# mLSTM stage: the per-head transposed readout (`turn`) is split into halves and issued from inside the next head's key/value projection loop

A Trainium2 kernel in Tile, reviewed for correctness before it was run.

## The reference

~~~python
import jax
import jax.numpy as jnp
from jax import lax
import numpy as np
D_MODEL = 1024
BATCH = 1
SEQ = 1024
DEPTH = 1
GRID_W = 64
CTX_LEN = 256
ATT_HEADS = 16
ATT_KV_HEADS = 4
ATT_HEAD_DIM = 64
ATT_GROUP = ATT_HEADS // ATT_KV_HEADS
WINDOW = 128
ATT_BLOCK = 128
ROPE_BASE = 10000.0
ATT_SCALE = ATT_HEAD_DIM ** -0.5
ML_HEADS = 4
ML_QK_DIM = 128
ML_V_DIM = 256
ML_CHUNK = 128
D_FF = 2816
CONV_W = 3
EPS = 1e-6
NEG_INF = -1e30
ATT_Q_W = ATT_HEADS * ATT_HEAD_DIM
ATT_KV_W = ATT_KV_HEADS * ATT_HEAD_DIM
ML_QK_W = ML_HEADS * ML_QK_DIM
ML_V_W = ML_HEADS * ML_V_DIM
ML_GATE_W = 2 * 2 * ML_HEADS
IN_SPLITS = (ATT_Q_W, ATT_KV_W, ATT_KV_W, ML_QK_W, ML_QK_W, ML_V_W, ML_V_W, ML_GATE_W, D_MODEL, D_MODEL)
IN_W = ATT_Q_W + 2 * ATT_KV_W + 2 * ML_QK_W + 2 * ML_V_W + ML_GATE_W + 2 * D_MODEL
kernel_name = "hybrid_mlstm_swa_dit_layer"
def rms_norm(x, w):
    xf = x.astype(jnp.float32)
    y = xf * lax.rsqrt(jnp.mean(xf * xf, axis=-1, keepdims=True) + EPS)
    return (y * w.astype(jnp.float32)).astype(x.dtype)
def modulate(h, shift, scale):
    return h * (1 + scale[:, None, :]) + shift[:, None, :]
def heads(a, n_heads, head_dim):
    return a.reshape(a.shape[0], a.shape[1], n_heads, head_dim)
def split_in_proj(p):
    parts, start = [], 0
    for width in IN_SPLITS:
        parts.append(p[..., start:start + width])
        start += width
    return parts
def axial_rope(rows):
    row = jnp.repeat(jnp.arange(rows, dtype=jnp.float32), GRID_W)
    col = jnp.tile(jnp.arange(GRID_W, dtype=jnp.float32), rows)
    n_freq = ATT_HEAD_DIM // 4
    inv_freq = ROPE_BASE ** (-jnp.arange(n_freq, dtype=jnp.float32) / n_freq)
    ang = jnp.concatenate([row[:, None] * inv_freq, col[:, None] * inv_freq], axis=-1)
    return jnp.cos(ang)[:, None, :], jnp.sin(ang)[:, None, :]
def apply_rope(x, cos, sin):
    xf = x.astype(jnp.float32)
    half = x.shape[-1] // 2
    x1, x2 = xf[..., :half], xf[..., half:]
    return jnp.concatenate([x1 * cos - x2 * sin, x1 * sin + x2 * cos], axis=-1).astype(x.dtype)
def windowed_gqa(q, k, v, k_ctx, v_ctx, sink):
    B, L, H, dh = q.shape
    T = ATT_BLOCK
    nb = L // T
    C = k_ctx.shape[1]
    qb = q.reshape(B, nb, T, ATT_KV_HEADS, ATT_GROUP, dh).swapaxes(0, 1)
    def band(a):
        ap = jnp.pad(a, ((0, 0), (T, T), (0, 0), (0, 0))).reshape(B, nb + 2, T, ATT_KV_HEADS, dh)
        w = jnp.concatenate([ap[:, :-2], ap[:, 1:-1], ap[:, 2:]], axis=2)
        return w.swapaxes(0, 1)
    kb, vb = band(k), band(v)
    sink_b = jnp.broadcast_to(sink.astype(jnp.float32).reshape(1, ATT_KV_HEADS, ATT_GROUP, 1, 1),
                              (B, ATT_KV_HEADS, ATT_GROUP, T, 1))
    key_off = jnp.arange(3 * T) - T
    rel = key_off[None, :] - jnp.arange(T)[:, None]
    def one_block(args):
        blk, qblk, kblk, vblk = args
        k_abs = blk * T + key_off
        valid = (jnp.abs(rel) <= WINDOW) & ((k_abs >= 0) & (k_abs < L))[None, :]
        s_lat = jnp.einsum('btkgd,bskd->bkgts', qblk, kblk).astype(jnp.float32) * ATT_SCALE
        s_lat = jnp.where(valid, s_lat, NEG_INF)
        s_ctx = jnp.einsum('btkgd,bskd->bkgts', qblk, k_ctx).astype(jnp.float32) * ATT_SCALE
        p = jax.nn.softmax(jnp.concatenate([s_lat, s_ctx, sink_b], axis=-1), axis=-1).astype(v.dtype)
        return (jnp.einsum('bkgts,bskd->btkgd', p[..., :3 * T], vblk)
                + jnp.einsum('bkgts,bskd->btkgd', p[..., 3 * T:3 * T + C], v_ctx))
    o = lax.map(one_block, (jnp.arange(nb), qb, kb, vb))
    return o.swapaxes(0, 1).reshape(B, L, H * dh)
def context_gqa(q_ctx, k_ctx, v_ctx, sink):
    B, C, H, dh = q_ctx.shape
    qg = q_ctx.reshape(B, C, ATT_KV_HEADS, ATT_GROUP, dh)
    s = jnp.einsum('btkgd,bskd->bkgts', qg, k_ctx).astype(jnp.float32) * ATT_SCALE
    sink_b = jnp.broadcast_to(sink.astype(jnp.float32).reshape(1, ATT_KV_HEADS, ATT_GROUP, 1, 1),
                              (B, ATT_KV_HEADS, ATT_GROUP, C, 1))
    p = jax.nn.softmax(jnp.concatenate([s, sink_b], axis=-1), axis=-1).astype(v_ctx.dtype)
    return jnp.einsum('bkgts,bskd->btkgd', p[..., :C], v_ctx).reshape(B, C, H * dh)
def mlstm_chunkwise(q, k, v, i_pre, f_pre, state):
    B, L, H, dqk = q.shape
    dv = v.shape[-1]
    T = ML_CHUNK
    nc = L // T
    def chunks(a):
        return a.astype(jnp.float32).reshape(B, nc, T, *a.shape[2:]).swapaxes(0, 1)
    qs, vs = chunks(q), chunks(v)
    ks = chunks(k) * (dqk ** -0.5)
    i_s = chunks(i_pre)
    lf_s = jax.nn.log_sigmoid(chunks(f_pre))
    tril = jnp.tril(jnp.ones((T, T), dtype=bool))
    def step(carry, xs):
        Cm, n, m = carry
        qc, kc, vc, ic, lfc = xs
        b = jnp.cumsum(lfc, axis=1).transpose(0, 2, 1)
        ih = ic.transpose(0, 2, 1)
        dmat = jnp.where(tril, b[..., :, None] - b[..., None, :] + ih[..., None, :], -jnp.inf)
        inter = b + m[..., None]
        m_t = jnp.maximum(inter, dmat.max(axis=-1))
        s = jnp.einsum('bthd,bshd->bhts', qc, kc) * jnp.exp(dmat - m_t[..., None])
        w_inter = jnp.exp(inter - m_t)
        num = (jnp.einsum('bhts,bshv->bthv', s, vc)
               + jnp.einsum('bthd,bhdv->bthv', qc, Cm) * w_inter.transpose(0, 2, 1)[..., None])
        nq = s.sum(axis=-1) + w_inter * jnp.einsum('bthd,bhd->bht', qc, n)
        den = jnp.maximum(jnp.abs(nq), jnp.exp(-m_t))
        h = num / den.transpose(0, 2, 1)[..., None]
        b_last = b[..., -1]
        a = b_last[..., None] - b + ih
        m_new = jnp.maximum(b_last + m, a.max(axis=-1))
        wk = jnp.exp(a - m_new[..., None]).transpose(0, 2, 1)[..., None]
        decay = jnp.exp(b_last + m - m_new)
        C_new = decay[..., None, None] * Cm + jnp.einsum('bshd,bshv->bhdv', kc * wk, vc)
        n_new = decay[..., None] * n + jnp.einsum('bshd->bhd', kc * wk)
        return (C_new, n_new, m_new), h
    state, hs = lax.scan(step, state, (qs, ks, vs, i_s, lf_s))
    return hs.swapaxes(0, 1).reshape(B, L, H, dv), state
def mlstm_bidirectional(q, k, v, g, q_c, k_c, v_c, g_c):
    B = q.shape[0]
    init = (jnp.zeros((B, ML_HEADS, ML_QK_DIM, ML_V_DIM), jnp.float32),
            jnp.zeros((B, ML_HEADS, ML_QK_DIM), jnp.float32),
            jnp.zeros((B, ML_HEADS), jnp.float32))
    def fl(a):
        return jnp.flip(a, axis=1)
    hc_f, st_f = mlstm_chunkwise(q_c, k_c, v_c, g_c[:, :, 0, 0], g_c[:, :, 0, 1], init)
    hc_b, st_b = mlstm_chunkwise(fl(q_c), fl(k_c), fl(v_c), fl(g_c[:, :, 1, 0]), fl(g_c[:, :, 1, 1]), init)
    h_f, _ = mlstm_chunkwise(q, k, v, g[:, :, 0, 0], g[:, :, 0, 1], st_f)
    h_b, _ = mlstm_chunkwise(fl(q), fl(k), fl(v), fl(g[:, :, 1, 0]), fl(g[:, :, 1, 1]), st_b)
    return h_f + fl(h_b), hc_f + fl(hc_b)
def mlstm_readout(h_tilde, o_pre, norm_w):
    B, L = h_tilde.shape[:2]
    hn = rms_norm(h_tilde, norm_w.reshape(ML_HEADS, ML_V_DIM)).reshape(B, L, ML_V_W)
    return hn.astype(o_pre.dtype) * jax.nn.sigmoid(o_pre)
def merge_branches(att, ml, ga_pre, gm_pre, w_branch_att, w_branch_ml, w_out):
    y = jax.nn.sigmoid(ga_pre) * (att @ w_branch_att) + jax.nn.sigmoid(gm_pre) * (ml @ w_branch_ml)
    return y @ w_out
def conv_ffn(h, w_up, conv_w, conv_b, w_down):
    L = h.shape[1]
    u = h @ w_up
    r = CONV_W // 2
    up = jnp.pad(u, ((0, 0), (r, r), (0, 0)))
    acc = conv_b
    for j in range(CONV_W):
        acc = acc + up[:, j:j + L] * conv_w[j]
    a, g = jnp.split(acc, 2, axis=-1)
    return (jax.nn.silu(g) * a) @ w_down
def setup_inputs(seed: int = 0) -> dict:
    key = jax.random.key(seed)
    ks = jax.random.split(key, 24)
    f32 = jnp.float32
    def nrm(k, shape, scale):
        return jax.random.normal(k, shape, f32) * scale
    gate_offset = jnp.array([0.0, 3.0], f32).reshape(1, 1, 2, 1)
    return {
        "x": nrm(ks[0], (BATCH, SEQ, D_MODEL), 1.0),
        "c": nrm(ks[1], (BATCH, D_MODEL), 1.0),
        "ctx": nrm(ks[2], (BATCH, CTX_LEN, D_MODEL), 1.0),
        "c_ctx": nrm(ks[3], (D_MODEL,), 1.0),
        "w_mod": nrm(ks[4], (DEPTH, D_MODEL, 6 * D_MODEL), 0.5 * D_MODEL ** -0.5),
        "b_mod": nrm(ks[5], (DEPTH, 6 * D_MODEL), 0.02),
        "norm1_w": 1.0 + nrm(ks[6], (DEPTH, D_MODEL), 0.02),
        "w_in": nrm(ks[7], (DEPTH, D_MODEL, IN_W), D_MODEL ** -0.5),
        "q_norm_w": 1.0 + nrm(ks[8], (DEPTH, ATT_HEAD_DIM), 0.02),
        "k_norm_w": 1.0 + nrm(ks[9], (DEPTH, ATT_HEAD_DIM), 0.02),
        "attn_sink": nrm(ks[10], (DEPTH, ATT_HEADS), 0.5),
        "ml_gate_b": gate_offset + nrm(ks[11], (DEPTH, 2, 2, ML_HEADS), 0.3),
        "ml_norm_w": 1.0 + nrm(ks[12], (DEPTH, ML_V_W), 0.02),
        "w_branch_att": nrm(ks[13], (DEPTH, ATT_Q_W, D_MODEL), ATT_Q_W ** -0.5),
        "w_branch_ml": nrm(ks[14], (DEPTH, ML_V_W, D_MODEL), ML_V_W ** -0.5),
        "w_out": nrm(ks[15], (DEPTH, D_MODEL, D_MODEL), D_MODEL ** -0.5),
        "norm2_w": 1.0 + nrm(ks[16], (DEPTH, D_MODEL), 0.02),
        "w_up": nrm(ks[17], (DEPTH, D_MODEL, 2 * D_FF), D_MODEL ** -0.5),
        "conv_w": nrm(ks[18], (DEPTH, CONV_W, 2 * D_FF), CONV_W ** -0.5),
        "conv_b": nrm(ks[19], (DEPTH, 2 * D_FF), 0.02),
        "w_down": nrm(ks[20], (DEPTH, D_FF, D_MODEL), D_FF ** -0.5),
    }
def reference(x, c, ctx, c_ctx, w_mod, b_mod, norm1_w, w_in, q_norm_w, k_norm_w, attn_sink,
              ml_gate_b, ml_norm_w, w_branch_att, w_branch_ml, w_out, norm2_w, w_up, conv_w, conv_b, w_down):
    B, L, _ = x.shape
    C = ctx.shape[1]
    rows = L // GRID_W
    cos, sin = axial_rope(rows)
    for l in range(DEPTH):
        mod = jax.nn.silu(c) @ w_mod[l] + b_mod[l]
        mod_c = jax.nn.silu(c_ctx)[None, :] @ w_mod[l] + b_mod[l]
        sh1, sc1, g1, sh2, sc2, g2 = jnp.split(mod, 6, axis=-1)
        sh1c, sc1c, g1c, sh2c, sc2c, g2c = jnp.split(mod_c, 6, axis=-1)
        h = modulate(rms_norm(x, norm1_w[l]), sh1, sc1)
        hc = modulate(rms_norm(ctx, norm1_w[l]), sh1c, sc1c)
        aq, ak, av, mq, mk, mv, mo, mg, ga, gm = split_in_proj(h @ w_in[l])
        aqc, akc, avc, mqc, mkc, mvc, moc, mgc, gac, gmc = split_in_proj(hc @ w_in[l])
        q = apply_rope(rms_norm(heads(aq, ATT_HEADS, ATT_HEAD_DIM), q_norm_w[l]), cos, sin)
        k = apply_rope(rms_norm(heads(ak, ATT_KV_HEADS, ATT_HEAD_DIM), k_norm_w[l]), cos, sin)
        v = heads(av, ATT_KV_HEADS, ATT_HEAD_DIM)
        k_ctx = rms_norm(heads(akc, ATT_KV_HEADS, ATT_HEAD_DIM), k_norm_w[l])
        v_ctx = heads(avc, ATT_KV_HEADS, ATT_HEAD_DIM)
        att = windowed_gqa(q, k, v, k_ctx, v_ctx, attn_sink[l])
        gates = mg.reshape(B, L, 2, 2, ML_HEADS) + ml_gate_b[l]
        gates_c = mgc.reshape(B, C, 2, 2, ML_HEADS) + ml_gate_b[l]
        ht, ht_c = mlstm_bidirectional(
            heads(mq, ML_HEADS, ML_QK_DIM), heads(mk, ML_HEADS, ML_QK_DIM), heads(mv, ML_HEADS, ML_V_DIM), gates,
            heads(mqc, ML_HEADS, ML_QK_DIM), heads(mkc, ML_HEADS, ML_QK_DIM), heads(mvc, ML_HEADS, ML_V_DIM), gates_c)
        ml = mlstm_readout(ht, mo, ml_norm_w[l])
        y = merge_branches(att, ml, ga, gm, w_branch_att[l], w_branch_ml[l], w_out[l])
        x_mid = x + g1[:, None, :] * y
        if l < DEPTH - 1:
            q_c = rms_norm(heads(aqc, ATT_HEADS, ATT_HEAD_DIM), q_norm_w[l])
            att_c = context_gqa(q_c, k_ctx, v_ctx, attn_sink[l])
            ml_c = mlstm_readout(ht_c, moc, ml_norm_w[l])
            y_c = merge_branches(att_c, ml_c, gac, gmc, w_branch_att[l], w_branch_ml[l], w_out[l])
            ctx = ctx + g1c[:, None, :] * y_c
            ctx = ctx + g2c[:, None, :] * conv_ffn(modulate(rms_norm(ctx, norm2_w[l]), sh2c, sc2c),
                                                   w_up[l], conv_w[l], conv_b[l], w_down[l])
        x = x_mid + g2[:, None, :] * conv_ffn(modulate(rms_norm(x_mid, norm2_w[l]), sh2, sc2),
                                              w_up[l], conv_w[l], conv_b[l], w_down[l])
    return x
_drawn_inputs = setup_inputs
def setup_inputs(seed=0):
    import zlib
    import numpy as np
    out = dict(_drawn_inputs(seed))
    spreads = {}
    factors = {'ctx': 4.151,
     'b_mod': 2.872,
     'norm1_w': 8.0,
     'q_norm_w': 8.0,
     'k_norm_w': 8.0,
     'attn_sink': 8.0,
     'ml_norm_w': 33.067,
     'norm2_w': 8.0,
     'conv_b': 8.0}
    for name, (base, spread) in spreads.items():
        noise = np.random.default_rng([zlib.crc32(name.encode()), seed]).standard_normal(out[name].shape)
        drawn = base * np.exp(spread * noise) if base else spread * noise
        out[name] = jnp.asarray(drawn.astype(out[name].dtype))
    for name, factor in factors.items():
        out[name] = (out[name] * factor).astype(out[name].dtype)
    return out
~~~

## The kernel before

This version passed the check below.

Parts that the change does not touch are left out, as marked.

~~~python
import math
from contextlib import ExitStack, nullcontext
import concourse.bass as bass
import concourse.tile as tile
from concourse import mybir
from concourse._compat import with_exitstack
F32 = mybir.dt.float32
F32R = mybir.dt.float32r
AF = mybir.ActivationFunctionType
ALU = mybir.AluOpType
AX = mybir.AxisListType
PSUM = bass.MemoryType.PSUM
DRAM = bass.MemoryType.DRAM
P = 128
D = 1024
L = 1024
NCTX = 256
NT = NCTX + L
KT = D // P
NB = L // P
NCB = NCTX // P
NBLK = NT // P
HD = 64
NKV = 4
GRP = 4
MLH = 4
DQK = 128
DV = 256
DVA = 258
DFF = 2816
NFC = DFF // P
EPS = 1e-6
NEG = -1e30
# ... lines 34 to 41 left out
class Weights:
    def __init__(self, nc, tc, ctx, width, bufs, raw_bufs, name):
# ... lines 44 to 47 left out
        self.rp = ctx.enter_context(tc.tile_pool(name=f"{name}_raw", bufs=raw_bufs, reuse_waits="tile"))
        self.hp = ctx.enter_context(tc.tile_pool(name=f"{name}_h", bufs=bufs, reuse_waits="tile"))
        self.lp = ctx.enter_context(tc.tile_pool(name=f"{name}_l", bufs=bufs, reuse_waits="tile"))
    def pair(self, src, n, block=None):
# ... lines 52 to 54 left out
        if block is None:
            raw = self.rp.tile([P, 2, self.W], F32, tag="raw", name=f"{self.name}r{i}")[:, :, :n]
        else:
            raw = block(f"{self.name}b{i}")[:, : 2 * n].rearrange("p (k c) -> p k c", k=2)
        nc.sync.dma_start(raw, src)
        h, lo = self.halves(i, n)
        self.last = copy_act(nc, h, raw)
        self.rest = nc.vector.tensor_tensor(lo, raw, h.bitcast(F32), op=ALU.subtract)
        return h, lo
    def halves(self, i, n):
        h = self.hp.tile([P, 2, self.W], F32R, tag="h", name=f"{self.name}h{i}")[:, :, :n]
        lo = self.lp.tile([P, 2, self.W], F32R, tag="l", name=f"{self.name}l{i}")[:, :, :n]
# ... lines 67 to 74 left out
def mm3(nc, ps, lhs, rhs, ls, rs, start=True, stop=True):
    n = len(lhs)
    for i in range(n):
        lh, ll = lhs[i]
        rh, rl = rhs[i]
        nc.tensor.matmul(ps, lh[:, ls], rh[:, rs], start=start and i == 0, stop=False)
        nc.tensor.matmul(ps, lh[:, ls], rl[:, rs], start=False, stop=False)
        nc.tensor.matmul(ps, ll[:, ls], rh[:, rs], start=False, stop=stop and i == n - 1)
def sl(a, n):
    return slice(a, a + n)
@with_exitstack
def layer_kernel(ctx: ExitStack, tc: tile.TileContext, A: dict, out: bass.AP, dbg=None):
    nc = tc.nc
    dbg = dbg or {}
    cp = ctx.enter_context(tc.tile_pool(name="cp", bufs=1, reuse_waits="tile"))
    dr = ctx.enter_context(tc.tile_pool(name="dr", bufs=1, space=DRAM, reuse_waits="tile"))
    ident = cp.tile([P, P], F32, name="ident")
    nc.sync.dma_start(ident, A["ident"])
    expo = cp.tile([P, 16], F32, name="expo")
    nc.gpsimd.memset(expo, -0.5)
    attT_d = dr.tile([D, L], F32, name="attT_d")
    mlT_d = dr.tile([D, L], F32, name="mlT_d")
    sga_d = dr.tile([D, L], F32, name="sga_d")
    sgm_d = dr.tile([D, L], F32, name="sgm_d")
    vecT = cp.tile([P, 256], F32, name="vecT")
    V_C, V_N1, V_N2, V_BM, V_CB, V_CW = 0, 16, 24, 32, 80, 124
    mods = cp.tile([P, 4, KT], F32, name="mods")
    m2 = cp.tile([P, 3, KT], F32, name="m2")
    g_d = [dr.tile([1, D], F32, name=f"g{i}_d") for i in range(2)]
    sil = cp.tile([P, KT, 2], F32, name="sil")
    psx = ExitStack()
    ps1 = psx.enter_context(tc.tile_pool(name="ps_mm", bufs=2, space=PSUM, reuse_waits="tile"))
    pst = psx.enter_context(tc.tile_pool(name="ps_tp", bufs=3, space=PSUM, reuse_waits="tile"))
    psx_s = ExitStack()
    pss = psx_s.enter_context(tc.tile_pool(name="ps_s", bufs=1, space=PSUM, reuse_waits="tile"))
    ph1 = ExitStack()
    hp = ph1.enter_context(tc.tile_pool(name="hTp", bufs=1, reuse_waits="tile"))
    hH = [hp.tile([P, L], F32R, name=f"hH{k}") for k in range(KT)]
    hL = [hp.tile([P, L], F32R, name=f"hL{k}") for k in range(KT)]
    hT = list(zip(hH, hL))
    gtile = hp.tile([P, NBLK, 16], F32, name="gtile")
    gb = hp.tile([P, 16], F32, name="gb")
    def mm_tile(name):
        return ps1.tile([P, 512], F32, tag="mm", name=name)
    def fl_tile(name):
        return ps1.tile([P, 512], F32, tag="fl", name=name, bufs=1)
    def tp_tile(name):
        return pst.tile([P, 512], F32, tag="tp", name=name)
    def s_tile(name):
        return pss.tile([P, 1024], F32, tag="s", name=name)
    kx_d = dr.tile([NCB, P, MLH * DQK], F32, name="kx_d")
    vx_d = dr.tile([NCB, P, MLH * DV], F32, name="vx_d")
    E = Ctx()
# ... lines 128 to 133 left out
    with ExitStack() as st:
        at = attention_setup(E, st)
        stage_startup(E, at)
        if "hT" in dbg:
            for k in range(KT):
                nc.sync.dma_start(dbg["hT"][0, k * P : (k + 1) * P], hH[k].bitcast(F32))
                nc.sync.dma_start(dbg["hT"][1, k * P : (k + 1) * P], hL[k].bitcast(F32))
        if dbg.get("stop") != "hT":
            stage_attention(E, st, at)
    if "attT" in dbg:
        dump(nc, tc, attT_d, dbg["attT"])
# ... lines 145 to 162 left out
def dump(nc, tc, src, dst):
    with tc.tile_pool(name="dump", bufs=2, reuse_waits="tile") as dp:
        for i in range(src.shape[0] // P):
            t = dp.tile([P, src.shape[1]], F32, tag="d", name=f"dump{i}")
            nc.sync.dma_start(t, src[i * P : (i + 1) * P])
            nc.sync.dma_start(dst[i * P : (i + 1) * P], t)
def mod_load(E, pool, n):
    E.wmod = pool.tile([P, 512], F32, tag="wmod", name=f"wmb{n}", bufs=1)
    E.nc.sync.dma_start(E.wmod, E.A["w_modB"][n // KT][:, n % KT])
def mod_product(E, pool, n, last):
    nc, (i, k) = E.nc, divmod(n, KT)
    q, o = i // 2, i % 2 * 4
    if k == 0:
        E.macc = pool.tile([P, 512], F32, tag="macc", name=f"macc{i}", bufs=1)
# ... lines 177 to 186 left out
def mod_row(E, pool, i, bank=None, row=None):
# ... lines 188 to 195 left out
    if i in (1, 7):
        pg = E.tp_tile(f"gT{q}") if bank is None else bank[:, P:]
        nc.tensor.transpose(pg[:KT, :P], E.m2[:, 0], E.ident)
        row = (pool.tile([P, 512], F32, tag="wmod", name=f"grow{q}", bufs=1) if row is None else row)[:KT, :P]
        nc.vector.tensor_copy(row, pg[:KT, :P])
        nc.sync.dma_start(E.g_d[q // 3].rearrange("o (k c) -> (o k) c", c=P), row)
def attention_setup(E, st):
    nc, tc, A = E.nc, E.tc, E.A
    ap = st.enter_context(tc.tile_pool(name="at1", bufs=1, reuse_waits="tile"))
    at = Ctx()
    maskA = ap.tile([P, 640], F32, name="maskA")
    mask7 = ap.tile([P, 512], F32, name="mask7")
    nsink = ap.tile([P, 16], F32, name="nsink")
    sink = ap.tile([P, 16], F32, name="sink")
    qw = ap.tile([P, 2, HD], F32, name="qw")
    TA = [ap.tile([P, NB, HD], F32, name=f"TA{i}") for i in range(2)]
    TB = [ap.tile([P, NB, HD], F32, name=f"TB{i}") for i in range(2)]
# ... lines 213 to 231 left out
    KcA = ap.tile([P, NKV, NCTX], F32R, name="KcA")
    KcB = ap.tile([P, NKV, NCTX], F32R, name="KcB")
    Vc = ap.tile([P, NCB, NKV, P], F32R, name="Vc")
    at.__dict__.update(maskA=maskA, mask7=mask7, nsink=nsink, sink=sink, qw=qw, TA=TA, TB=TB, KcA=KcA, KcB=KcB, Vc=Vc, constants=constants, tables=tables)
    return at
def stage_startup(E, at):
    nc, tc, A, ident, expo, vecT, mods = E.nc, E.tc, E.A, E.ident, E.expo, E.vecT, E.mods
    mm_tile, tp_tile, s_tile, wts = E.mm_tile, E.tp_tile, E.s_tile, E.wts
    H = KT // 2
    with ExitStack() as st:
        sp = st.enter_context(tc.tile_pool(name="st1", bufs=1, reuse_waits="tile"))
        wp = st.enter_context(tc.tile_pool(name="stw", bufs=2, reuse_waits="tile"))
        xp = st.enter_context(tc.tile_pool(name="stx", bufs=11, reuse_waits="tile"))
        def block(name):
            return xp.tile([P, D], F32, tag="x", name=name)
        rows = sp.tile([P, 2, P], F32, name="vrows")
# ... lines 248 to 256 left out
        ss = sp.tile([P, NBLK], F32, name="ss")
        rs = sp.tile([P, NBLK], F32, name="rs")
# ... lines 259 to 263 left out
        def norm(i, t, late=None):
            junk = wp.tile([P, D], F32, tag="junk", name=f"xj{i}", bufs=1)
# ... lines 266 to 280 left out
        def modulation(i):
            mrow = sp.tile([P, 1024], F32, name=f"mrow{i}", tag="mrow")[:2]
# ... lines 283 to 293 left out
        def modulated(c, k, hi, lo, src, nm):
            w = hi.shape[1]
            f = sp.tile([P, 512], F32, tag="hf", name=f"hf{nm}", bufs=3)[:, :w]
            nc.scalar.activation(f, src, AF.Identity, bias=mods[:, 2 + c, k : k + 1], scale=mods[:, c, k : k + 1])
            split_from(nc, hi, lo, f)
        hc = [[sp.tile([P, NCTX], F32R, name=f"hc{x}{k}") for x in "HL"] for k in range(KT)]
# ... lines 300 to 313 left out
        for i in range(2):
            for k in range(KT):
                w = block(f"wm{i}_{k}")
                nc.sync.dma_start(w, A["w_modA"][i][:, k])
                for n in range(2):
                    nc.tensor.matmul(
                        pm[i][n], sil[:, k], w[:, n * 512 : (n + 1) * 512], start=k == 0, stop=k == KT - 1
                    )
                if i == 0 and k in (3, 4):
                    xc.append(load(k - 3))
            if i == 0:
# ... lines 325 to 327 left out
                for k2 in range(2):
                    context(k2, turn_context(k2))
        at.constants()
        wkc = wts.load(A["w_kc"], 256, block)
        pts = [turn_context(k2) for k2 in (2, 3)]
# ... lines 333 to 335 left out
        def k_stack(kf, nh, name):
            w = nh * HD
            kk = wp.tile([P, 512], F32, tag="kk", name=f"kk{name}", bufs=1)
# ... lines 339 to 342 left out
            kl = wp.tile([P, 512], F32, tag="kl", name=f"kl{name}", bufs=1)
# ... lines 344 to 351 left out
        X = {}
# ... lines 353 to 360 left out
        def latents(n):
            for _ in range(min(n, len(pieces))):
                t, k = pieces.pop(0)
                if k == 0:
                    for c in range(4):
                        norm(NCB + 4 * t + c, X[4 * t + c], wts.last if t == 0 and c >= 2 else None)
                latent(t, k)
        pkc = [mm_tile(f"pkc{c}") for c in range(NCB)]
        both(pkc, wkc, 256, range(0, KT, 2))
        kc = [wp.tile([P, 256], F32, tag="kc", name=f"kc{c}", bufs=2) for c in range(NCB)]
# ... lines 371 to 379 left out
        def context_values(prior):
            for c in range(NCB):
                pv = pvc[c][:, :256].rearrange("p (h d) -> p h d", d=HD)
                with tc.issue_after(prior[0].ins):
                    copy_act(nc, at.Vc[:, c, :, 0:HD], pv)
                with tc.issue_after(prior[1].ins):
                    nc.vector.tensor_tensor(at.Vc[:, c, :, HD:P], pv, at.Vc[:, c, :, 0:HD].bitcast(F32), op=ALU.subtract)
        def context_keys():
            for c in range(NCB):
                ps = kc[c]
                sq = wp.tile([P, 256], F32, tag="sq", name=f"sqc{c}", bufs=1)
                nc.scalar.activation(sq, ps[:, :256], AF.Square)
                rstd = wp.tile([P, 4], F32, tag="ssc", name=f"ssc{c}", bufs=2)
# ... lines 393 to 395 left out
                kf = wp.tile([P, 256], F32, tag="qf", name=f"kcf{c}", bufs=2)
                kv4 = kf.rearrange("p (h d) -> p h d", d=HD)
                with tc.issue_after(first[1].ins):
                    nc.vector.tensor_tensor(
                        kv4, ps[:, :256].rearrange("p (h d) -> p h d", d=HD), rstd[:, :, None].to_broadcast([P, NKV, HD]), op=ALU.mult
                    )
                nc.vector.tensor_tensor(kv4, kv4, at.qw[:, 1, None, :].to_broadcast([P, NKV, HD]), op=ALU.mult)
                kk, kl = k_stack(kf, NKV, f"c{c}")
                for src, dst in ((kk, at.KcA), (kl, at.KcB)):
                    pt = tp_tile(f"kct{c}")
                    for h in range(NKV):
                        nc.tensor.transpose(pt[:, h * P : (h + 1) * P], src[:, h * P : (h + 1) * P], ident)
                    copy_act(nc, dst[:, :, c * P : (c + 1) * P], pt.rearrange("p (h t) -> p h t", h=NKV))
        cs = sp.tile([P, NB, HD], F32, name="cs")
        for i in range(4):
# ... lines 411 to 416 left out
            for k in range(0, KT, 2):
                h, lo = wts.pair(A["w_cx"][i][:, k : k + 2, :], 388, block)
                w += [(h[:, j], lo[:, j]) for j in range(2)]
                both(pcx, w + [None] * (KT - len(w)), 388, (k,))
                latents(1)
                if i == 0 and k == 0:
                    first = wts.last, wts.rest
                if i == 0 and k == 2:
                    context_values((wts.last, wts.rest))
                if i == 1 and k < 4:
                    for c in range(2 * k, 2 * k + 4, 2):
                        X[4 + c // 2] = load(NCB + 4 + c // 2)
            if i == 2:
                at.tables(cs)
            if i == 0:
                context_keys()
            for c in range(NCB):
                ps = pcx[c]
                kvx = wp.tile([P, 388], F32, tag="kvx", name=f"kvx{i}_{c}", bufs=3)
# ... lines 436 to 445 left out
def stage_attention(E, st, at):
    nc, tc, A, ident, expo, hT, wts, vecT = E.nc, E.tc, E.A, E.ident, E.expo, E.hT, E.wts, E.vecT
    mm_tile, tp_tile, s_tile, attT_d = E.mm_tile, E.tp_tile, E.s_tile, E.attT_d
    maskA, mask7, nsink, sink, TA, TB = at.maskA, at.mask7, at.nsink, at.sink, at.TA, at.TB
    KcA, KcB, Vc = at.KcA, at.KcB, at.Vc
    kp = st.enter_context(tc.tile_pool(name="atk", bufs=2, reuse_waits="tile"))
    wp = st.enter_context(tc.tile_pool(name="atw", bufs=2, reuse_waits="tile"))
    pp = st.enter_context(tc.tile_pool(name="atp", bufs=4, reuse_waits="tile"))
    fp = st.enter_context(tc.tile_pool(name="atf", bufs=2, reuse_waits="tile"))
    dp = st.enter_context(tc.tile_pool(name="atm", bufs=1, reuse_waits="tile"))
    G = {}
    S1, S2, S3, S4 = {}, {}, {}, {}
    def proj(g, b):
        if b == 0:
            G[g] = dict(
                w=wts.load(A["w_att0"] if g == 0 else A["w_att"][g - 1], 400 if g == 0 else 384),
                KA=kp.tile([P, L], F32R, tag="KA", name=f"KA{g}"),
                KB=kp.tile([P, L], F32R, tag="KB", name=f"KB{g}"),
                V=kp.tile([P, NB, P], F32R, tag="V", name=f"V{g}"),
# ... lines 465 to 471 left out
        V = G[g]["V"]
        copy_act(nc, V[:, b, 0:HD], ps[:, 320:384])
        nc.vector.tensor_tensor(V[:, b, HD:P], ps[:, 320:384], V[:, b, 0:HD].bitcast(F32), op=ALU.subtract)
        sq = wp.tile([P, 320], F32, tag="sq", name=f"sq{n}", bufs=1)
        nc.scalar.activation(sq, ps[:, :320], AF.Square)
        ss = wp.tile([P, 8], F32, tag="ss", name=f"ss{n}", bufs=6)
# ... lines 478 to 481 left out
        qf = wp.tile([P, 320], F32, tag="qf", name=f"qf{n}", bufs=2)
        t2 = wp.tile([P, 320], F32, tag="t2", name=f"t2{n}", bufs=2)
# ... lines 484 to 495 left out
    def stacks(g, b):
        n = f"{g}_{b}"
        qf, ss = S1.pop((g, b))
        kf = wp.tile([P, 2, HD], F32, tag="kf", name=f"kf{n}", bufs=2)
# ... lines 500 to 504 left out
        QT = wp.tile([P, 512], F32R, tag="QT", name=f"QT{n}", bufs=3)
        Q4 = QT.rearrange("p (i r t) -> p r i t", i=2, r=2)
        pq = pt[:, 0:256].rearrange("p (i t) -> p i t", i=2)
        halves = slice(0, HD), slice(HD, P)
        for r in range(2):
            hi, lo = halves[r], halves[1 - r]
            copy_act(nc, Q4[hi, r], pq[hi])
        ts = sl(b * P, P)
        copy_act(nc, G[g]["KA"][:, ts], pt[:, 256:384])
        for r in range(2):
            hi, lo = halves[r], halves[1 - r]
            nc.vector.tensor_tensor(Q4[lo, r], pq[hi], Q4[hi, r].bitcast(F32), op=ALU.subtract)
        nc.vector.tensor_tensor(G[g]["KB"][:, ts], pt[:, 256:384], G[g]["KA"][:, ts].bitcast(F32), op=ALU.subtract)
        S2[(g, b)] = (QT, ss)
    def scores(g, b):
# ... lines 520 to 523 left out
        W = nl + NCTX
        off = 512 - nl
        mask = maskA[:, 128:640] if b == 0 else (mask7 if b == NB - 1 else maskA)
        KA, KB = G[g]["KA"], G[g]["KB"]
        st4 = wp.tile([P, 16], F32, tag="st", name=f"st{n}", bufs=4)
        Ps, prior = [], None
        for h in range(4):
# ... lines 531 to 538 left out
            pm = pp.tile([P, 640], F32, tag="P", name=f"P{n}_{h}", bufs=8)
# ... lines 540 to 555 left out
    def pv(g, b):
# ... lines 557 to 559 left out
        po = mm_tile(f"po{n}")
        parts = []
        def values(kb, prior=None):
            ph, plo = parts[kb]
            v = G[g]["V"][:, b0 + kb] if kb < b1 - b0 else Vc[:, kb - (b1 - b0), g]
            with behind(prior):
                nc.tensor.matmul(po, v, ph, start=kb == 0, stop=False)
                nc.tensor.matmul(po, v, plo, start=False, stop=kb == nk - 1)
        for kb in range(nk):
# ... lines 569 to 571 left out
            ph = pp.tile([P, 512], F32R, tag="ph", name=f"ph{n}_{kb}", bufs=3)
            plo = pp.tile([P, 512], F32R, tag="pl", name=f"pl{n}_{kb}", bufs=3)
            split_from(nc, ph, plo, pt)
            parts.append((ph, plo))
            if kb >= 2:
                values(kb - 2)
        values(nk - 2)
        values(nk - 1, FILL.products(6))
        o2 = wp.tile([HD, 512], F32, tag="o2", name=f"o2{n}", bufs=1)
# ... lines 581 to 586 left out
    FW = {}
    def behind(prior):
        return nullcontext() if prior is None else tc.issue_after(prior.ins)
    class Filler:
        def __init__(self):
            self.todo = []
        def products(self, n, prior=None):
            last = None
            while self.todo and n:
                with behind(prior):
                    last = self.todo.pop(0)()
                n -= 1
            return last
    FILL = Filler()
    FILL.tile = None
    def filler(n):
        c, t = n // 2, n % 2
        if t == 0:
            fh = fp.tile([P, KT, P], F32R, tag="fh", name=f"fh{c}")
            fl = fp.tile([P, KT, P], F32R, tag="fl", name=f"fl{c}")
            for i in range(2):
                raw = wts.rp.tile([P, 2, 400], F32, tag="raw", name=f"fr{c}_{i}").rearrange("p a b -> p (a b)")
# ... lines 609 to 615 left out
        def one(i, w, x):
            return lambda: nc.tensor.matmul(ps, w, x, start=i == 0, stop=i == len(todo) - 1)
        FILL.todo = [one(i, w, x) for i, (w, x) in enumerate(todo)]
        FILL.tile = c, t, ps
    def filled():
        if not FILL.todo and FILL.tile is None:
            return
        FILL.products(len(FILL.todo))
        c, t, ps = FILL.tile
        FILL.tile = None
        o = fp.tile([P, 512], F32, tag="fo", name=f"fo{c}_{t}", bufs=1)
# ... lines 627 to 629 left out
    SKIPS = (6, 12, 18)
    seq = [(g, b) for g in range(NKV) for b in range(NB)]
    N = len(seq)
    done = 0
    mod_load(E, dp, 0)
    for n in range(N + 5):
        if n % 2 and done < 48:
            mod_product(E, dp, done, 48)
            done += 1
        if n < N:
            proj(*seq[n])
        if 0 <= n - 1 < N:
            stacks(*seq[n - 1])
        if n not in SKIPS and n < N + len(SKIPS):
            filler(n - sum(s < n for s in SKIPS))
        if 0 <= n - 3 < N:
# ... lines 646 to 652 left out
def stage_mlstm(E, st):
# ... lines 654 to 656 left out
    psd = E.psx_s.enter_context(tc.tile_pool(name="ps_d", bufs=2, space=PSUM, reuse_waits="tile"))
    E.d_tile = lambda name: psd.tile([P, 512], F32, tag="d", name=name)
    mp = st.enter_context(tc.tile_pool(name="ml1", bufs=1, reuse_waits="tile"))
    kp = st.enter_context(tc.tile_pool(name="mlk", bufs=13, reuse_waits="tile"))
    vp = st.enter_context(tc.tile_pool(name="mlv", bufs=13, reuse_waits="tile"))
    mlw = mp.tile([P, 2 * MLH], F32, name="mlw")
    nc.sync.dma_start(mlw, A["ml_norm_w"])
    mlmask = mp.tile([P, 2, P], F32, name="mlmask")
    nc.sync.dma_start(mlmask, A["mlmask"])
    ones2 = mp.tile([P, 4], F32, name="ones2")
    nc.gpsimd.memset(ones2, 0.0)
    nc.gpsimd.memset(ones2[:, 0:1], 1.0)
    zz = mp.tile([P, P], F32, name="zz")
    nc.gpsimd.memset(zz, 0.0)
    ones = mp.tile([P, P], F32, name="onesm")
    nc.gpsimd.memset(ones, 1.0)
    def b512(name):
        return bp.tile([P, 512], F32R, tag="b512", name=name)
    H = {}
# ... lines 676 to 679 left out
    def v_tiles(h, j, src):
        vh = vp.tile([P, DVA], F32R, tag="VH", name=f"VH{h}_{j}")
        vl = vp.tile([P, DVA], F32R, tag="VL", name=f"VL{h}_{j}")
# ... lines 683 to 686 left out
    def load_kv(h):
        src, w = A["w_ml"][h], []
        for k2 in range(KT // 2):
            if h == 0 or k2 < KT // 2 - 1:
                hi, lo = wts.pair(src[:, 2 * k2 : 2 * k2 + 2, :], 384)
            else:
                hi, lo = wts.halves(f"kv{h}", 384)
                for j in range(2):
                    raw = bp.tile([P, 512], F32, tag="b512", name=f"wr{h}_{j}")[:, :384]
# ... lines 696 to 699 left out
    def proj_kv(h):
        w = H[h].pop("wkv")
        ks, vs = [None] * NBLK, [None] * NBLK
        for j in orders(h)[0][1]:
            k = kp.tile([P, DQK], F32, tag="k", name=f"k{h}_{j}")
            if j < NCB:
                nc.sync.dma_start(k, E.kx_d[j][:, h * DQK : (h + 1) * DQK])
                vr = kp.tile([P, DV], F32, tag="vr", name=f"vr{h}_{j}", bufs=2)
                nc.sync.dma_start(vr, E.vx_d[j][:, h * DV : (h + 1) * DV])
                vs[j] = v_tiles(h, j, vr)
            else:
                ps = mm_tile(f"kv{h}_{j}")
                mm3(nc, ps[:, :384], hT, w, sl((j - NCB) * P, P), sl(0, 384))
                kc = copy_act(nc, k, ps[:, 0:DQK], scale=DQK ** -0.5)
                vs[j] = v_tiles(h, j, ps[:, 128:384])
            ks[j] = k
            if h and j == orders(h)[0][1][5]:
                decays(h, tc.issue_after(kc.ins))
            if h == 0 and j - NCB in (0, 3):
                branch_sums()
        H.setdefault(h, {}).update(k=ks, V=vs)
    def proj_q(h):
        w = wts.load(A["w_mlqo"][h], 384)
        H.setdefault(h, {})["wqo"] = w
        qT = []
        for t in range(2):
            ps = mm_tile(f"q{h}_{t}")
            mm3(nc, ps, w, hT, sl(0, DQK), sl(t * 512, 512))
            qh, ql = b512(f"qh{h}_{t}"), b512(f"ql{h}_{t}")
            split_from(nc, qh, ql, ps)
            qT.append((qh, ql))
        H[h]["qT"] = qT
    def trans_k(h):
# ... lines 733 to 740 left out
        H[h]["kT"] = kT
    def halves(h):
        return (1, 0) if h % 2 == 0 else (0, 1)
    def proj_o(h):
        w = H[h]["wqo"]
        sgs = [rp.tile([P, 2, 512], F32, tag="sg", name=f"sg{h}_{t}", bufs=2) for t in range(2)]
        for t in halves(h):
            for v in range(2):
                ps = mm_tile(f"mo{h}_{t}_{v}")
# ... lines 750 to 753 left out
    GC = {}
    def gate_math():
        with ExitStack() as s2:
            gp = s2.enter_context(tc.tile_pool(name="gt", bufs=1, reuse_waits="tile"))
            def t128(name):
                return gp.tile([P, P], F32, name=name)
            lf = gp.tile([P, NBLK, 8], F32, name="lf")
            gv = gtile.rearrange("p j (d f h) -> p j d f h", d=2, f=2)
            fin = gp.tile([P, NBLK, 8], F32, name="fin")
            nc.vector.tensor_copy(fin.rearrange("p j (d h) -> p j d h", d=2), gv[:, :, :, 1])
            e = gp.tile([P, NBLK, 8], F32, name="ge")
            nc.scalar.activation(e, fin, AF.Abs)
            nc.scalar.activation(e, e, AF.Exp, scale=-1.0)
            u1 = gp.tile([P, NBLK, 8], F32, name="gu")
            nc.vector.tensor_scalar(u1, e, 1.0, None, op0=ALU.add)
            nc.scalar.activation(lf, u1, AF.Ln)
            r1 = gp.tile([P, NBLK, 8], F32, name="gr")
# ... lines 771 to 779 left out
            row = gp.tile([1, 2 * P], F32, name="grow_s")
# ... lines 781 to 808 left out
            mrow = gp.tile([1, P], F32, name="gmrow")
# ... lines 810 to 817 left out
            mprev = gp.tile([P, 1], F32, name="gmp")
# ... lines 819 to 833 left out
            dec = mp.tile([P, P], F32, name="dec")
# ... lines 835 to 841 left out
            u_d = dr.tile([P, P], F32, name="u_d")
# ... lines 843 to 848 left out
            call = mp.tile([P, 512], F32, name="gcall")
# ... lines 850 to 857 left out
    DM = {}
    def masked(h):
        for i in range(2):
            for d, _ in orders(h):
                t = i ^ d
                u = DM[h, t, d] = wp.tile([P, 4, P], F32, tag="ub", name=f"ub{h}_{t}_{d}", bufs=4)
# ... lines 864 to 880 left out
    EARLY = 2
    def states(h):
        col, ks, VA = GC["col"], H[h]["k"], H[h]["V"]
        Cs = [None, None]
        CHL = [{}, {}]
        def update(d, i, c):
            r = rowidx(d, h, c)
            nm = f"{h}_{d}_{i}"
            kh = wp.tile([P, DQK], F32R, tag="kwh", name=f"kwh{nm}", bufs=3)
            kl = wp.tile([P, DQK], F32R, tag="kwl", name=f"kwl{nm}", bufs=3)
# ... lines 891 to 893 left out
            pd = psd.tile([P, 512], F32, tag="d", name=f"dC{nm}")
            mm3(nc, pd[:, :DVA], [(kh, kl)], [VA[c]], sl(0, P), sl(0, DVA))
            if i == 0:
                Cs[d] = wp.tile([P, DVA], F32, tag=f"C{d}", name=f"C{nm}", bufs=1)
# ... lines 898 to 902 left out
            if i >= NCB - 1:
                ch = wp.tile([P, DVA], F32R, tag=f"CH{d}", name=f"CH{nm}", bufs=3)
                cl = wp.tile([P, DVA], F32R, tag=f"CL{d}", name=f"CL{nm}", bufs=3)
# ... lines 906 to 911 left out
    def core(h):
# ... lines 913 to 916 left out
        SD = [[None, None], [None, None]]
# ... lines 918 to 928 left out
        hf = rp.tile([P, NB, DV], F32, tag="hf", name=f"hf{h}", bufs=1)
        def output(d, i, c, first):
# ... lines 931 to 938 left out
            num = wp.tile([P, 260], F32, tag="num", name=f"nm{nm}", bufs=3)
# ... lines 940 to 960 left out
        hd["hf"] = hf
    def readout(h):
        hf, sgs = H[h]["hf"], H[h]["sg"]
        for t in halves(h):
            if h < MLH - 1:
                nc.scalar.activation(sgs[t], sgs[t], AF.Sigmoid)
            rr = rp.tile([P, 8], F32, tag="rr", name=f"rr{h}_{t}", bufs=2)
            for c in range(4):
                junk = rp.tile([P, 512], F32, tag="mo", name=f"rj{h}_{t}_{c}", bufs=2)
                nc.scalar.activation(junk[:, :DV], hf[:, 4 * t + c], AF.Square, accum_out=rr[:, c : c + 1])
            nc.gpsimd.tensor_scalar(rr[:, 0:4], rr[:, 0:4], 1.0 / DV, EPS, op0=ALU.mult, op1=ALU.add)
            nc.gpsimd.tensor_tensor(rr[:, 4:8], rr[:, 0:4], expo[:, 0:4], op=ALU.pow)
            for c in range(4):
                x = hf[:, 4 * t + c]
                E.turned = nc.vector.tensor_scalar(x, x, rr[:, 4 + c : 5 + c], None, op0=ALU.mult)
    def turn(h):
        hf, sgs = H[h]["hf"], H[h]["sg"]
        for t in halves(h):
            for v in range(2):
                pt = tp_tile(f"mt{h}_{t}_{v}")
                for c in range(4):
                    nc.tensor.transpose(pt[:, c * P : (c + 1) * P], hf[:, 4 * t + c, v * P : (v + 1) * P], ident)
                o = rp.tile([P, 512], F32, tag="mo", name=f"mo{h}_{t}_{v}", bufs=2)
                nc.vector.scalar_tensor_tensor(o, pt, mlw[:, 2 * h + v : 2 * h + v + 1], sgs[t][:, v], op0=ALU.mult, op1=ALU.mult)
                nc.sync.dma_start(mlT_d[h * DV + v * P : h * DV + (v + 1) * P, t * 512 : (t + 1) * 512], o)
    E.sums_d = {n: dr.tile([P, 4, KT // 2, 512], F32, name=f"{n}_d") for n in ("s_ba", "t_at", "s_bm")}
    SUMS = [(n, i) for n in ("s_ba", "t_at", "s_bm") for i in range(KT // 2)]
    def branch_sums():
        n, i = SUMS.pop(0)
        two = [rp.tile([P, 4, DV], F32, tag="sg", name=f"{n}{i}_{j}", bufs=2) for j in range(2)]
        x, y, z, w = [t.rearrange("p c d -> p (c d)")[:, o : o + 512] for t in two for o in (0, 512)]
        tt = nc.vector.tensor_tensor
        if n[0] == "s":
# ... lines 994 to 1012 left out
    bp = st.enter_context(tc.tile_pool(name="mlb", bufs=15, reuse_waits="tile"))
    wp = st.enter_context(tc.tile_pool(name="mlw", bufs=2, reuse_waits="tile"))
    rp = st.enter_context(tc.tile_pool(name="mlr", bufs=2, reuse_waits="tile"))
    load_kv(0)
    proj_kv(0)
    trans_k(0)
    states(0)
    proj_q(0)
    masked(0)
    decays(0, nullcontext())
    for h in range(MLH):
        core(h)
        proj_o(h)
        readout(h)
        if h + 1 < MLH:
            load_kv(h + 1)
        if h + 1 < MLH:
            masked(h + 1)
        if h + 1 < MLH:
            proj_kv(h + 1)
            turn(h)
            trans_k(h + 1)
            states(h + 1)
        if h == MLH - 1:
            turn(h)
        if h + 1 < MLH:
            proj_q(h + 1)
            for _ in range((3, 4, 3)[h]):
                branch_sums()
def stage_tail(E, st):
    nc, tc, A, ident, expo, vecT, dr, out, dbg = E.nc, E.tc, E.A, E.ident, E.expo, E.vecT, E.dr, E.out, E.dbg
    attT_d, mlT_d, sga_d, sgm_d = E.attT_d, E.mlT_d, E.sga_d, E.sgm_d
    mm_tile, tp_tile, s_tile = E.mm_tile, E.tp_tile, E.s_tile
    V_N2, V_BM, V_CB, V_CW = 24, 32, 80, 124
    tp1 = st.enter_context(tc.tile_pool(name="tl1", bufs=1, reuse_waits="tile"))
    sX, sA = ExitStack(), ExitStack()
    left = lambda name, bufs: sX.enter_context(tc.tile_pool(name=name, bufs=bufs, reuse_waits="tile"))
# ... lines 1050 to 1053 left out
    def op4(name, dt=F32R):
        return op4p.tile([P, 1024], dt, tag="o4", name=name)
    def op2(name, dt=F32R):
        return op2p.tile([P, 512], dt, tag="o2", name=name)
    def load_raw(src, nm, ks=range(2)):
        raws = {}
        for k4 in ks:
            raws[k4] = raw = rawp.tile([P, 4, 512], F32, tag="raw", name=f"{nm}r{k4}")
# ... lines 1062 to 1077 left out
    xm_d = dr.tile([L, D], F32, name="xm_d")
    y1_d = dr.tile([D, L], F32, name="y1_d")
    sM = ExitStack()
    mp = sM.enter_context(tc.tile_pool(name="tlm", bufs=1, reuse_waits="tile"))
    gp = sM.enter_context(tc.tile_pool(name="tlg", bufs=1, reuse_waits="tile"))
    def x512(name, dt=F32R, pool=None):
# ... lines 1084 to 1086 left out
        return xts[pool].tile([P, 512], dt, tag="x", name=name)
    g1b = tp1.tile([P, D], F32, name="g1b")
    g2b = tp1.tile([P, D], F32, name="g2b")
# ... lines 1090 to 1094 left out
    def ahead(pool, src, tag, nm, bufs, order):
        got, todo = {}, list(order)
        def take(*which):
            while todo and (which not in got or len(got) < bufs - 4):
                j = todo.pop(0)
                got[j] = pool.tile([P, 512], F32, tag=tag, name=f"{nm}{j[0]}{j[1]}{j[2]}", bufs=bufs)
# ... lines 1101 to 1115 left out
    FACT = {
# ... lines 1117 to 1119 left out
    HOME = {"a": (6, 0, 2, 5) * 3 + (6, 0), "m": (3, 5, 2) * 4 + (5, None)}
    ML, SPLIT = {}, {}
    def ml_sums(i):
        if i == 0:
            for m in (0, 1):
                ML[m] = rawp.tile([P, 4, 512], F32, tag="raw", name=f"tm{m}")
# ... lines 1126 to 1135 left out
    def operand(nm, i, x):
        p, k0 = i // 2, i % 2 * 2
        if nm == "m" and x == "a" and p in (2, 3, 4, 6):
            raw = ML[{2: 1, 3: 0, 4: 2, 6: 3}[p]][k0 : k0 + 2]
        else:
            if nm == "a" and x == "w" and i < 2:
                raw = rawp.tile([P, 2, 512], F32, tag="raw", name=f"b{nm}{x}r{i}")
# ... lines 1143 to 1162 left out
    def branch(nm, sg_d, pool):
# ... lines 1164 to 1166 left out
        def fetch(j):
            for q in quarters[4 * j : 4 * j + 4]:
                rs, ts = place(*q)
                got[q] = [gp.tile([P, 512], F32, tag="sg", name=f"sg{nm}{q[0]}{q[1]}{q[2]}", bufs=8), None]
                nc.scalar.dma_start(got[q][0], sg_d[rs, ts])
                if nm == "m" and j == 0:
                    fetch1(q)
        def fetch1(q):
            rs, ts = place(*q)
            got[q][1] = mp.tile([P, 512], F32, tag="y1", name=f"y1{q[0]}{q[1]}{q[2]}", bufs=4)
            nc.scalar.dma_start(got[q][1], y1_d[rs, ts])
        def gated(q, c, src, dst=None):
# ... lines 1179 to 1193 left out
            with ExitStack() as pin:
                if 0 and (nm, i) in SPLIT:
                    pin.enter_context(tc.issue_after(SPLIT[nm, i].ins))
                split_from(nc, yh, yl, sg)
            yT[q[1]][q[0] * 4 + c] = (yh, yl)
        X, Y = sets if nm == "a" else sets[::-1]
        for p in range(7):
            ps = (X, Y)[p % 2]
            for i in (2 * p, 2 * p + 1):
                if queue:
                    ready.append(operands(*queue.pop(0)))
                if i in FETCH[nm]:
                    fetch(FETCH[nm].index(i))
                if nm == "m" and i == 7:
                    for c in range(4):
                        fetch1((1, 1, c))
                if nm == "a" and i in SUMS_AT:
                    ml_sums(SUMS_AT.index(i))
                for j, (a, w) in enumerate(ready.pop(0)):
                    k = i % 2 * 2 + j
                    for c in range(4):
                        cs = sl(c * P, P)
                        product(nc, ps[c], [(w[0][:, cs], w[1][:, cs])], [a], p in (0, 1, 3) and k == 0, k == 3)
            for c in range(4):
                if p == 0:
# ... lines 1219 to 1235 left out
    SUMS_AT = (4, 6, 8, 10)
    FETCH = dict(a=(0, 4, 6, 12), m=(0, 4, 9, 12))
# ... lines 1238 to 1245 left out
    accp = sA.enter_context(tc.tile_pool(name="accp", bufs=8, side="right", reuse_waits="tile"))
    acc = [None] * NB
    for b in (4, 5, 6, 7, 0, 1, 2, 3):
        acc[b] = accp.tile([P, D], F32, tag="a", name=f"acc{b}")
        nc.sync.dma_start(acc[b], A["x"][b * P : (b + 1) * P])
    xj = tp1.tile([P, 640], F32, name="xj")[:, :512]
# ... lines 1252 to 1262 left out
    RS = {}
    def square(b, n=1):
        if n == 0:
            RS[b] = tp1.tile([P, 4], F32, name=f"rrx{b}")
# ... lines 1267 to 1274 left out
    H = KT // 2
    B = {}
# ... lines 1277 to 1316 left out
    NK = NFC // 2
    T = dr.tile([P, 4, NK, 512], F32, name="wt_d")
# ... lines 1319 to 1329 left out
    U = Units(
        nc, lambda j: A["w_up"][j], lambda n: rawp.tile([P, KT, 256], F32, tag="raw", name=n), op4, op2,
        lambda tag, n: dict(A=mm_tile, F=E.fl_tile, B=tp_tile, C=lambda n: E.c_tile(n))[tag](n),
        lambda tag, n: accp.tile([P, L], F32, tag="a", name=n), B,
# ... lines 1334 to 1349 left out
    psc = st.enter_context(tc.tile_pool(name="ps_c", bufs=2, space=PSUM, reuse_waits="tile"))
    E.c_tile = lambda n: psc.tile([P, 512], F32, tag="C", name=n)
# ... lines 1352 to 1402 left out
def product(nc, ps, lhs, rhs, start, stop=True):
    n = len(lhs)
    for i in range(n):
        (lh, ll), (rh, rl) = lhs[i], rhs[i]
        nc.tensor.matmul(ps, lh, rh, start=start and i == 0, stop=False, skip_group_check=True)
        nc.tensor.matmul(ps, lh, rl, start=False, stop=False, skip_group_check=True)
        nc.tensor.matmul(ps, ll, rh, start=False, stop=stop and i == n - 1, skip_group_check=True)
class Units:
    def __init__(self, nc, src, raw, op4, op2, bank, out, B):
# ... lines 1412 to 1479 left out
    def rest(self, j):
        nc, B, op = self.nc, self.B, self.op
        pa, ua = self.mid.pop(j)
        if j not in self.Q:
            self.prep(j)
        if len(self.Q[j]) == 1:
            self.prep2(j)
        q1, q2, r2 = self.Q.pop(j)
# ... lines 1488 to 1501 left out
def stage_ffn(E, st):
    nc, tc, A, vecT, dr, out = E.nc, E.tc, E.A, E.vecT, E.dr, E.out
    xm_d, g2b, U, ur = E.xm_d, E.g2b, E.U, E.accp
    V_CB, V_CW = 80, 124
    sA, sX = E.sA, E.sX
    NK, H = NFC // 2, slice(0, 512)
    f_d = dr.tile([DFF, L], F32, name="f_d")
    s1_d, s2_d = [dr.tile([NK * P, L], F32, name=f"{n}_d") for n in ("fs1", "fs2")]
    T, weight_sums = E.T, E.weight_sums
    rawp, op4, op2 = E.rawp, E.op4, E.op2
    def conv_gate(j, ua, ug):
        res = []
        for u, ch in ((ua, j), (ug, NFC + j)):
            r = ur.tile([P, L], F32, tag="a", name=f"cv{j}_{ch}")
# ... lines 1516 to 1528 left out
    def hidden_sums(k, fb):
        fa, o = [ur.tile([P, L], F32, tag="a", name=f"f{x}{k}") for x in "as"]
# ... lines 1531 to 1543 left out
    PRODS = [
# ... lines 1545 to 1554 left out
    def operands(i):
        p, k0, n = pieces[i]
        if i % 7 < 2:
            raw = rawp.tile([P, 2, D], F32, tag="raw", name=f"dr{i}")
# ... lines 1559 to 1565 left out
        for k in range(n):
            pairs = []
            for r, x in zip(raw, "fw"):
                pr = [E.x512(f"d{x}{y}{i}_{k}", pool=homes[i % len(homes)]) for y in "hl"]
                split_from(nc, *pr, r[:, k])
                pairs.append(pr)
            out.append(pairs)
        return out
    def sums(j, a):
        if 0 <= j < NK:
            if j >= E.w_early:
                weight_sums(j, *[w[:, t] for w in [ur.tile([P, L], F32, tag="a", name=f"w{x}{j}") for x in "ab"] for t in (t0, t1)])
# ... lines 1578 to 1600 left out
    dx = st.enter_context(tc.tile_pool(name="ffx", bufs=4, side="right", reuse_waits="tile"))
    U2 = [E.x512(f"u2_{c}", F32, 3) for c in range(4)]
    U4 = [E.x512(f"u4_{c}", F32, 3) for c in range(4)]
    def finish(q, ps, add):
# ... lines 1605 to 1607 left out
        for c in range(4):
            x = dx.tile([P, 512], F32, tag="xm", name=f"xm{q}{c}")
# ... lines 1610 to 1620 left out
    def ahead(q, add):
        r, ns = q[0], (t0, t1)[q[1]]
        xm = []
        for c in range(4):
            x = dx.tile([P, 512], F32, tag="xm", name=f"xa{c}")
# ... lines 1626 to 1630 left out
    LAST = list(range(48, 64))
# ... lines 1632 to 1641 left out
    TAIL = 3
# ... lines 1643 to 1646 left out
    for p in range(7):
# ... lines 1648 to 1650 left out
        if p == 6:
            XM = ahead((1, 0), U2)
        while ix < len(pieces) and pieces[ix][0] == p:
            ops += ready[ix] if ix < len(ready) else operands(ix)
            ix += 1
            for _ in range(2 if ix in (5, 8, 11) else 1 if 4 <= ix < 17 else 0):
                last_row()
            if ix == 17:
                for i in (6, 7):
                    mod_row(E, None, i, banks[1][3], U4[2])
                nc.sync.dma_start(g2b, E.g_d[1].to_broadcast([P, D]))
            n0 = len(ops) - pieces[ix - 1][2]
            for k in range(n0, min(len(ops), NK - TAIL if p == 6 else NK)):
                (fh, fl), w = ops[k]
                for c in range(4):
                    cs = sl(c * P, P)
                    product(nc, ps[c], [(fh[:, cs], fl[:, cs])], [w], first and k == 0, k == NK - 1)
        if p == 0:
            for c in range(4):
# ... lines 1670 to 1696 left out
def host_arrays(inp):
# ... lines 1698 to 1728 left out
    a["w_g"] = np.stack([pk(w[:, c * P : (c + 1) * P]) for w in (ga, gm) for c in range(8)])
    def halves(w):
        return np.stack([pk(w[:, :512]), pk(w[:, 512:])])
    a["w_ba"], a["w_bm"], a["w_o"] = halves(f["w_branch_att"][0]), halves(f["w_branch_ml"][0]), halves(f["w_out"][0])
    wu = f["w_up"][0]
    a["w_up"] = np.stack(
        [cat(wu[:, u * P : (u + 1) * P], wu[:, DFF + u * P : DFF + (u + 1) * P]) for u in range(NFC)]
    )
    a["w_dn"] = halves(f["w_down"][0])
    a["q_norm_w"], a["k_norm_w"], a["sink"] = f["q_norm_w"], f["k_norm_w"], f["attn_sink"]
    a["gate_b"] = f["ml_gate_b"].reshape(1, 16)
# ... lines 1740 to 1755 left out
def kernel(**inputs):
# ... lines 1757 to 1761 left out
    A = {
        k: nc.dram_tensor(f"in_{k}", v.shape, mybir.dt.from_np(v.dtype), kind="ExternalInput").ap()
        for k, v in arrays.items()
    }
    out = nc.dram_tensor("out_0", (L, D), F32, kind="ExternalOutput").ap()
# ... lines 1767 to 1771 left out
~~~

## The change

The transposes and gated stores of head h-1 used to run as one block after `proj_kv(h)`. The change lets `turn` take a list of halves and calls it from within the `proj_kv(h)` loop at two chosen chunk counts. The 16 transposes per half and their vector work can then interleave with the projection matmuls and `v_tiles` work of the next head. The last head still turns both halves at once through the default argument.

~~~diff
--- before.py
+++ after.py
@@ -712,8 +712,11 @@
                 mm3(nc, ps[:, :384], hT, w, sl((j - NCB) * P, P), sl(0, 384))
                 kc = copy_act(nc, k, ps[:, 0:DQK], scale=DQK ** -0.5)
                 vs[j] = v_tiles(h, j, ps[:, 128:384])
             ks[j] = k
+            if h and j >= NCB:
+                at = (1, 3)
+                turn(h - 1, [i for i in range(2) if at[i] == len(vs) - vs.count(None)])
             if h and j == orders(h)[0][1][5]:
                 decays(h, tc.issue_after(kc.ins))
             if h == 0 and j - NCB in (0, 3):
                 branch_sums()
@@ -972,11 +975,11 @@
             nc.gpsimd.tensor_tensor(rr[:, 4:8], rr[:, 0:4], expo[:, 0:4], op=ALU.pow)
             for c in range(4):
                 x = hf[:, 4 * t + c]
                 E.turned = nc.vector.tensor_scalar(x, x, rr[:, 4 + c : 5 + c], None, op0=ALU.mult)
-    def turn(h):
+    def turn(h, parts=(0, 1)):
         hf, sgs = H[h]["hf"], H[h]["sg"]
-        for t in halves(h):
+        for t in [halves(h)[i] for i in parts]:
             for v in range(2):
                 pt = tp_tile(f"mt{h}_{t}_{v}")
                 for c in range(4):
                     nc.tensor.transpose(pt[:, c * P : (c + 1) * P], hf[:, 4 * t + c, v * P : (v + 1) * P], ident)
@@ -1029,9 +1032,8 @@
         if h + 1 < MLH:
             masked(h + 1)
         if h + 1 < MLH:
             proj_kv(h + 1)
-            turn(h)
             trans_k(h + 1)
             states(h + 1)
         if h == MLH - 1:
             turn(h)
~~~

## The check

The check is the build for the chip, then a run in the instruction-level simulator with its race detector on. The run must end, and the outputs must be finite and agree with the reference within bounds. The ways it can end:

A. it passes
B. a data race: two accesses to the same memory (SBUF, PSUM or DRAM) that nothing orders, a PSUM bank conflict among them
C. a semaphore race: a wait that different increments can meet, or an increment or clear that is not ordered with a wait and can change what the wait sees
D. deadlock or hang: instructions wait on each other for ever, whether the build finds the cycle, the simulator stops, or the run times out
E. NaN or inf turns up in an output or on the way
F. wrong values: finite, but they differ from the reference by more than the check allows
G. a read of memory that was never written or still holds another tile's data, or an access out of bounds
H. the build refuses the kernel: no space, an operand or instruction that the hardware rules do not allow, or a check of the builder such as low-precision accumulation
I. the chip stops the program with an error

## The review, before the run

**Coverage of `turn` (least trusted place).** The old call wrote both halves of head h for h = 0, 1, 2. The new calls depend on two conditions together: `if h and j >= NCB:` and `at[i] == len(vs) - vs.count(None)` with `at = (1, 3)`.

`vs` starts as `[None] * NBLK`, ten entries, and `vs[j]` is filled in both branches, context chunks included. The count is therefore of all chunks so far, not of latent chunks.

The definition of `orders` is not shown, but its order can be inferred. The list includes context chunks, because the loop has the branch `if j < NCB:`. The recurrence must consume context before latents. `states` keeps states from `if i >= NCB - 1`, which makes steps 0 and 1 the context. Both directions therefore begin with chunks {0, 1}, as 0,1,2..9 or 1,0,9..2.

Trace for h = 1, 2, 3:
- Trip 0: context, count 1, guard false, no call.
- Trip 1: context, count 2, guard false.
- Trip 2: first latent, count 3, list is `[1]`, so `turn(h-1, [1])`.
- Trips 3 to 9: counts 4 to 10, list is `[]`, no work.

Part 0 needs count 1 at a latent chunk, which never occurs. The unconditional `turn(h)` after `proj_kv(h + 1)` is deleted, and the remaining one runs only for `h == MLH - 1`. So `halves(h)[0]` is never turned for heads 0, 1 and 2.

**What stays unwritten.** With `halves` giving (1, 0) for even heads and (0, 1) for odd ones, these parts of `mlT_d` get no store:
- rows 0–255, columns 512–1023
- rows 256–511, columns 0–511
- rows 512–767, columns 512–1023

That is 3 × 256 × 512 floats, three eighths of the tensor. `mlT_d` is a DRAM tile whose only visible writer is the `dma_start` in `turn`. `stage_tail` takes `mlT_d` as the activation of the "m" branch, and the reference needs every row and token there. Tile can order a read only behind writes that exist. The loads fetch never-written bytes, which the simulator holds as NaN.

**Slots and deadlock.** `sg` has two slots, allocated by `proj_o` and by `branch_sums`. An unturned half simply has its last access earlier, at the Sigmoid or the `proj_o` work, so it releases sooner. `hf` has `bufs=1` and is next written in `core(h+1)`, after every turn. Each `tp` bank is filled by four transposes and drained by one vector op. The `mo` tile waits only for an earlier store or `junk` use. No tile is held across a wait on a later instruction.

**Ordering.** `turn` reads `hf` after the in-place `tensor_scalar` in `readout(h-1)`, traced earlier, and reads `sgs[t]` after the Sigmoid. Tile derives both edges and all semaphores. The PSUM transposes into `pt` and the vector read are in one tile, so the bank is serialized.

**Python scope.** `turn` and `halves` are closures defined before `proj_kv` is called. `H[h - 1]` still holds `hf` and `sg`. `kc` is set before its use in `decays`. `vs.count(None)` compares operand pairs with None, which is harmless.

**Shapes and numerics.** `turn`'s body is unchanged: 128×128 transposes into a 512-column bank, and the same store slices. What is written is right; the fault is what is missing.

**E or G.** The first event is the read of DRAM that no instruction wrote. The NaN is its symptom, so the report could be worded either way.

Chances: A 3%, B 1%, C 1%, D 3%, E 36%, F 4%, G 50%, H 2%, I 0%.

Forecast: G

## The result

The version produced NaN or inf.

~~~text
NonfiniteError: mlT_d_65 has 65536 nan elements, 100%
~~~

## The repair

A later version passed the same check. Against the failing version:

~~~diff
--- before.py
+++ after.py
@@ -707,20 +707,20 @@
                 vr = kp.tile([P, DV], F32, tag="vr", name=f"vr{h}_{j}", bufs=2)
                 nc.sync.dma_start(vr, E.vx_d[j][:, h * DV : (h + 1) * DV])
                 vs[j] = v_tiles(h, j, vr)
             else:
                 ps = mm_tile(f"kv{h}_{j}")
                 mm3(nc, ps[:, :384], hT, w, sl((j - NCB) * P, P), sl(0, 384))
                 kc = copy_act(nc, k, ps[:, 0:DQK], scale=DQK ** -0.5)
                 vs[j] = v_tiles(h, j, ps[:, 128:384])
             ks[j] = k
-            if h and j >= NCB:
-                at = (1, 3)
+            if h:
+                at = (2, 3)
                 turn(h - 1, [i for i in range(2) if at[i] == len(vs) - vs.count(None)])
             if h and j == orders(h)[0][1][5]:
                 decays(h, tc.issue_after(kc.ins))
             if h == 0 and j - NCB in (0, 3):
                 branch_sums()
         H.setdefault(h, {}).update(k=ks, V=vs)
     def proj_q(h):
         w = wts.load(A["w_mlqo"][h], 384)
         H.setdefault(h, {})["wqo"] = w
~~~

## Why

**The fault.** The change removes the `turn(h)` that followed `proj_kv(h + 1)` and replaces it with a call that depends on two conditions:

`if h and j >= NCB:`
`at = (1, 3)`
`turn(h - 1, [i for i in range(2) if at[i] == len(vs) - vs.count(None)])`

The guard admits only latent chunks. The count, however, covers every chunk, because `vs[j]` is filled in both branches, including the one under `if j < NCB:`.

`NCTX` is 256 and `P` is 128, so `NCB` is 2. `NBLK` is 10, so the loop has ten trips if it visits each chunk once. The definition of `orders` is left out. If it puts the two context chunks first, as the recurrence requires, the trips run as follows for h = 1, 2, 3:

- Trips 0 and 1 are context chunks. The counts are 1 and 2, and the guard is false.
- Trip 2 is the first latent chunk. The count is 3, the list is `[1]`, and the second half of `halves(h - 1)` is turned.
- Trips 3 to 9 have counts 4 to 10. The list is empty.

The value `at[0]`, which is 1, is met only on trip 0, where the guard is false. The first half of heads 0, 1 and 2 is therefore never turned. The only other call, under `if h == MLH - 1:`, turns head 3 alone.

**From there to the message.** Each store in `turn` covers a block of P rows and 512 columns of `mlT_d`, which is 128 × 512 = 65536 elements. An unturned half lacks two such blocks. Three heads lack six blocks, or 393216 of the 1048576 elements.

No other visible line writes `mlT_d`, so those bytes keep the simulator's NaN fill. The message reports 65536 NaN elements at 100%, which is the size of exactly one store block. That fits a load of one block that no store ever filled. Such a read has no writer for Tile to order it behind, so no race is involved.

**The repair.** It changes two lines, `if h:` and `at = (2, 3)`. With the guard gone, the call is reached on every trip. The count rises by one per trip, so it equals 2 once (trip 1) and 3 once (trip 2), whatever the order of chunks. Each half is turned exactly once, and every block of `mlT_d` gets its store. This cures the fault and does not merely silence the check.

Of the two lines, removing `j >= NCB` restores the coverage. Under the inferred order, `at = (2, 3)` with the old guard would still skip count 2. Conversely, `if h:` with `at = (1, 3)` would reach both halves, on trips 0 and 2. The new tuple then only moves the first half one trip later. No run of either half-repair is shown.

**What is not settled.** The message does not name the block, the head or the reading instruction, and the loads of `mlT_d` in the tail are left out. The context-first order is inferred. The repair covers both halves in any order, so it does not test the inference. The failure supports it in part: had trips 0 and 2 both been latent chunks, both halves would have been turned.

## On a chip

Yes, it would do harm: by the code, six 128 × 512 blocks of the DRAM tile `mlT_d` are never stored, and the merge would use whatever bytes that memory held before. The result would be wrong, probably without an error, but no run on a chip is shown.

## The review in hindsight

The review named the cause. The deciding step was to notice that the guard and the counter measure different things: "The count is therefore of all chunks so far, not of latent chunks." It then counted the trips and concluded "Part 0 needs count 1 at a latent chunk, which never occurs." It also predicted which parts would stay unwritten, and the reported 65536 elements are the size of one store block, half of one of those parts.

It chose letter G at 50 over E at 36, and the result was E. It had written "The NaN is its symptom, so the report could be worded either way." The choice rested on treating the read of unwritten DRAM as the first event. With memory that starts as NaN, what the tool reported was non-finite data in `mlT_d`, so the symptom gave the result its name.

The inferred chunk order was flagged as an inference and argued from the code, which was fair because `orders` is left out. One slip stands in the text under The change, not in the review: it says "16 transposes per half", but two values of `v` times four of `c` give 8.

## What to carry to other kernels

When an unconditional call is moved into a loop and gated by a guard and a counter, check that both refer to the same trips, then list the trips on which each required part fires. Here each half had to be turned exactly once for every head. A read of a DRAM scratch block whose only store is skipped has no writer for the scheduler to order it behind, and in the simulator the loss showed up here as NaN in that tensor. Comparing the reported element count with the size of one store helps identify what was skipped.
